# A change to a kernel

A Trainium2 kernel in raw Bass. Each change is traced through the code before it is run; then its result is given, and at the end why.

## The inputs

From the reference program:

~~~python
D_MODEL = 1024
BATCH = 1
SEQ = 256
DEPTH = 2
HEAD_DIM = 64
H_A = 4
H_B = 4
H_C = 4
H_D = 4
N_BRANCH = 4
BRANCH_WIDTH = 4 * HEAD_DIM
N_ALIBI = H_A + H_B
MOBA_BLOCK = 256
MOBA_TOPK = 3
MOBA_Q_CHUNK = 32
NSA_CMP_LEN = 32
NSA_CMP_STRIDE = 16
NSA_CMP_HIDDEN = 4 * HEAD_DIM
NSA_SLC_BLOCK = 64
NSA_TOP_N = 16
NSA_WINDOW = 512
NSA_Q_CHUNK = 64
NSA_FORCE_BONUS = 1.0e4
ATTN_Q_BLOCK = 128
MLA_Q_RANK = 256
MLA_KV_RANK = 128
MLA_NOPE = 64
MLA_ROPE = 32
MLA_V = 64
ROPE_BASE = 10000.0
MEM_LEN = 256
N_MEM_HEADS = 4
D_FF = 2816
N_SUBLAYERS = 4
ALPHA = (2 * DEPTH) ** 0.25
BETA = (8 * DEPTH) ** -0.25
LN_EPS = 1e-5
RMS_EPS = 1e-6
NEG_INF = -1e30
MAX_POS_OFFSET = 4096
N_IN = sum(IN_SPLITS)
FOX_F_OFFSET = 3 * H_A * HEAD_DIM + H_B * HEAD_DIM + 6 * HEAD_DIM + 3 * H_B + 3 * H_C * HEAD_DIM
kernel_name = "hybrid_moba_nsa_fox_mla_deepnorm"
~~~

The reference program's inputs, by name, type and shape:

~~~text
x: float32 [1, 256, 1024]
mem: float32 [1, 256, 1024]
positions: int32 [1, 256]
ln_g: float32 [2, 4, 1024]
ln_b: float32 [2, 4, 1024]
ffn1_w_in: float32 [2, 1024, 5632]
ffn1_w_out: float32 [2, 2816, 1024]
ffn2_w_in: float32 [2, 1024, 5632]
ffn2_w_out: float32 [2, 2816, 1024]
w_in: float32 [2, 1024, 6704]
b_in: float32 [2, 6704]
w_branch: float32 [2, 4, 256, 1024]
w_o: float32 [2, 1024, 1024]
mla_q_norm: float32 [2, 256]
mla_w_uq: float32 [2, 256, 384]
mla_kv_norm: float32 [2, 128]
mla_w_ukv: float32 [2, 128, 512]
nsa_cmp_pos: float32 [2, 2, 32, 64]
nsa_cmp_w1: float32 [2, 2, 2048, 256]
nsa_cmp_w2: float32 [2, 2, 256, 64]
xa_w_q: float32 [2, 1024, 256]
xa_w_kv: float32 [2, 1024, 512]
xa_w_o: float32 [2, 256, 1024]
~~~

## The kernel

This version passes the check below. Parts that the changes do not touch are left out, as marked.

~~~python
from contextlib import ExitStack
import numpy as np
import concourse.bass as bass
from concourse import mybir
F32 = mybir.dt.float32
F32R = mybir.dt.float32r
I32 = mybir.dt.int32
ACT = mybir.ActivationFunctionType
ALU = mybir.AluOpType
AX = mybir.AxisListType
P = 128
D = 1024
S = 256
L = 2
FF = 2816
KT = D // P
TT = S // P
FT = FF // P
HD = 64
NH = 4
CMP = 15
CMPW = 16
WINDOW = 80
# ... lines 24 to 30 left out
WT_SLOTS = 6
AHEAD = WT_SLOTS - 1
A_Q, A_K, A_V, B_Q, B_KC, B_KS, B_VS, B_KW, B_VW, B_G = 0, 256, 512, 768, 1024, 1152, 1216, 1280, 1344, 1408
C_Q, C_K, C_V, C_F, D_CQ, D_CKV, D_KR, G_M = 1420, 1676, 1932, 2188, 2192, 2448, 2576, 2608
# ... lines 35 to 48 stand in the diff
MIXER += [("xk", 0), ("xk", 1), ("xv", 0), ("xv", 1), ("xq", 0), ("xq", 1), ("xo", 0), ("xo", 1)]
FFN_UNITS = 3 * FT
MIX0 = FFN_UNITS
# ... lines 52 to 71 stand in the diff
    if _u[0] == "branch":
        ENDS_UNIT[f"y{_u[1]}_{4 * _u[2] + 3}"] = _n
PA_MID = [n for n in PA if n not in ENDS_UNIT]
PD_MID = [n for n in PD if n not in ENDS_UNIT]
HEADS = [(0, h, "d") for h in range(NH)] + [(1, h, "c") for h in range(NH)] + [(2, h, "a") for h in range(NH)]
CMP_SLOT = len(HEADS)
HEADS += [(3, 0, "cmp")] + [(3, h, kind) for h in range(NH) for kind in ("s", "w")]
NSLOT = len(HEADS)
# ... lines 80 to 106 left out
        at = C_ALIBI + 256 * i
# ... lines 108 to 131 left out
def build(nc, a, out):
    with ExitStack() as ctx:
        def sb(name, shape, dt=F32):
            return ctx.enter_context(nc.sbuf_tensor(name, shape, dt))
        def sem(name):
            return ctx.enter_context(nc.semaphore(name))
# ... lines 138 to 149 left out
        qA, kA, vA = sb("qA", [P, 2, S]), sb("kA", [P, 2, S]), sb("vA", [P, TT, 256])
# ... lines 151 to 153 left out
        blkh, blkl = sb("blkh", [P, 32 * CMPW + WINDOW - CMPW], F32R), sb("blkl", [P, 32 * CMPW + WINDOW - CMPW], F32R)
        hkh, hkl = sb("hkh", [P, 2, CMPW], F32R), sb("hkl", [P, 2, CMPW], F32R)
        hvh, hvl = sb("hvh", [P, 2, NH, 32], F32R), sb("hvl", [P, 2, NH, 32], F32R)
# ... lines 157 to 177 left out
        ps = ctx.enter_context(nc.psum_tensor("ps", [P, 8, 512], F32))
        cqf, sq, rms = gates[:, 0:3, :], gates[:, 3:6, :], gates[:, 6:8, :]
        krt, krs = gates[:, 8, :], gates[:, 9, :]
        hT = gates[:, 14, 0:2 * CMPW].rearrange("p (k c) -> p k c", k=2)
        hx, hu = gates[0:CMPW, 10:12, :], gates[0:CMPW, 12:14, :]
# ... lines 183 to 188 left out
        xq, xk, xv = qA, kA, vA
# ... lines 190 to 195 left out
        units_used = sem("units_used")
        pa_ready, pa_out = sem("pa_ready"), sem("pa_out")
        pd_ready, pd_out = sem("pd_ready"), sem("pd_out")
# ... lines 199 to 202 left out
        tp_ready, xf_done, xT_ready = sem("tp_ready"), sem("xf_done"), sem("xT_ready")
# ... lines 204 to 210 left out
        blk_ready, hu_done, hg_done, hid_ready, gelu_done = (sem(n) for n in ("blk_ready", "hu_done", "hg_done",
# ... lines 212 to 217 left out
        xk_out, xv_out, xq_out = sem("xk_out"), sem("xv_out"), sem("xq_out")
# ... lines 219 to 229 left out
        def col(i):
# ... lines 231 to 299 left out
        def split_views(unit, rslot, w):
            r = raw[:, rslot, :]
            kind = unit[0]
            if kind == "kr":
                s_, d_ = raw_view(unit, rslot), w.rearrange("p (kt n) -> p kt n", kt=KT)
# ... lines 305 to 307 left out
            if kind == "uq":
                s_ = r[:, 0:384].rearrange("p (kh n) -> p kh n", n=96)
                d_ = w[:, 0:512].rearrange("p (kh n) -> p kh n", n=P)
                return [(s_, d_[:, :, 0:96]), (s_[:, :, 80:96], d_[:, :, 96:112]), (s_[:, :, 64:80], d_[:, :, 112:128])]
            if kind == "ukv":
                s_ = r[:, 0:512].rearrange("p (h c n) -> p c h n", h=NH, c=2)
                return [(s_, w[:, 0:512].rearrange("p (c h n) -> p c h n", h=NH, c=2))]
            if kind == "w2":
                s_ = raw_view(unit, rslot)
# ... lines 317 to 328 left out
        def at(l, per_layer, n):
            return l * per_layer + n
        def unit_done(l, j, more=0):
            return units_before(l, j, more) + 1 + WT_SLOTS
        def signal(name):
            return units_used if name in ENDS_UNIT else pa_ready if name in PA else pd_ready
# ... lines 335 to 339 left out
        def free(l, name):
            own = PA if name in PA else PD
            return (pa_out if name in PA else pd_out), at(l, len(own), own.index(name) + 1)
# ... lines 343 to 373 left out
        def _(sp):
# ... lines 375 to 425 left out
        def _(pool):
# ... lines 427 to 461 left out
            def norm(l, s):
# ... lines 463 to 470 left out
                for t in range(TT):
                    pool.tensor_tensor(xb[:, t, :], xb[:, t, :], gb[:, 0, :], ALU.mult).then_inc(x_mul, 1)
                    pool.wait_ge(x_mul, at(l, 4 * TT, TT * s + t + 1))
                    pool.tensor_tensor(xb[:, t, :], xb[:, t, :], gb[:, 1, :], ALU.add).then_inc(x_done, 1)
            with pool.Fori(0, L) as l:
                bl = a["b_in"][l].unsqueeze(0)
                for to, frm, n in ((0, A_V, 256), (256, B_VS, HD), (320, B_VW, HD), (384, C_V, 256)):
                    pool.dma_start(vbias[:, to:to + n], bl[:, frm:frm + n].broadcast_to([P, n])).then_inc(vb_in, 16)
# ... lines 479 to 484 left out
        def turned(t, k):
            return ps[:, (6, 2)[t] + k // 4, P * (k % 4):P * (k % 4) + P]
        def pa_tile(name):
            return ps[:, PA.index(name) % 2, :]
# ... lines 489 to 494 stand in the diff
        def value_tile(kind, h, t):
            if kind == "s":
                return vB[:, t, 0:HD]
            if kind == "w":
                return vB[:, t, HD:2 * HD]
# ... lines 500 to 502 left out
        def _(pe):
            def mm3(o, lh, ll, rh, rl, first, last):
                pe.matmul(o, lh, rh, start=first, stop=False)
                pe.matmul(o, lh, rl, start=False, stop=False)
                return pe.matmul(o, ll, rh, start=False, stop=last)
# ... lines 508 to 515 left out
            def take(l, j, more=0):
                pe.wait_ge(lo_done, units_before(l, j, more) + RAW_SLOTS + 1)
                s_ = j % WT_SLOTS
                return wh[:, s_, :], wl[:, s_, :]
# ... lines 520 to 526 left out
            def feature_tile(o, h_, l_, l, ln=None):
                hv, lv = (w.rearrange("p (kt n) -> p kt n", kt=KT) for w in (h_, l_))
                for k in range(KT):
                    if ln is not None and k % 2 == 0:
                        pe.wait_ge(xT_ready, at(l, 16, 4 * ln + k // 2 + 1))
                    last = mm3(o, hv[:, k, :], lv[:, k, :], xTh[:, k, :], xTl[:, k, :], k == 0, k == KT - 1)
                return last
# ... lines 534 to 550 left out
            def ffn(l, which, j0, ln):
                def hidden(f, j, more=0, ln_=None):
                    h_, l_ = take(l, j, more)
                    pe.wait_ge(gu_out, at(l, 2 * FT, FT * which + f + 1) + more * 2)
                    feature_tile(ps[:, 4 + f % 2, 0:S], h_, l_, l, ln_).then_inc(units_used, 1)
                    h_, l_ = take(l, j + 1, more)
                    feature_tile(ps[:, 4 + f % 2, S:2 * S], h_, l_, l).then_inc(units_used, 1)
                def down_half(f, t, h_, l_):
                    th, tl = (w[:, hidden_slot(f), P * t:P * t + P] for w in (oTh, oTl))
# ... lines 560 to 563 left out
                def down(f, j, more=0):
                    h_, l_ = take(l, j, more)
# ... lines 566 to 622 left out
            def turn(l, n):
# ... lines 624 to 634 left out
            def values(l, n):
                b, h, kind = HEADS[n]
                pair = 2 * b + h // 2
                pe.wait_ge(pt_out, at(l, NSLOT, n + 2))
# ... lines 639 to 647 left out
                if kind in "dca" and h % 2 == 0:
                    pe.wait_ge(o_out, at(l, PAIRS, pair + 1))
# ... lines 650 to 654 left out
            def project(l):
                for n in range(NPROJ):
                    if n in (U_CV, U_AV):
# ... lines 658 to 667 stand in the diff
                        feature_tile(pa_tile(name)[:, 0:S], h_, l_, l, 1 if n == 0 else None).then_inc(signal(name), 1)
                    elif n == U_KR:
                        pe.wait_ge(*free(l, "kr"))
                        feature_tile(pd_tile("kr")[:, 0:S], h_, l_, l).then_inc(signal("kr"), 1)
                    elif n == U_VS:
# ... lines 673 to 683 stand in the diff
                                last = mm3(pd_tile(name)[:, 0:S], h_[:, c0:c0 + P], l_[:, c0:c0 + P],
                                           oTh[:, k, :], oTl[:, k, :], k == 0, k == 1)
                            last.then_inc(signal(name), 1)
                    elif n == U_UKV:
                        for i in range(2):
                            pe.wait_ge(*free(l, f"kn{i}"))
                            mm3(pa_tile(f"kn{i}")[:, 0:S], h_[:, P * i:P * i + P], l_[:, P * i:P * i + P],
                                oTh[:, 2, :], oTl[:, 2, :], True, True).then_inc(signal(f"kn{i}"), 1)
                        for t in range(TT):
# ... lines 693 to 727 stand in the diff
                        for t in range(TT):
# ... lines 729 to 736 stand in the diff
                            last = pe.matmul(pd_tile(f"turn{br}")[:, CMPW * k:CMPW * k + CMPW],
                                             hx[:, br, P * k:P * k + P], ident[0:CMPW, 0:CMPW], start=True, stop=True)
                        last.then_inc(signal(f"turn{br}"), 1)
                    if n == 7:
                        pe.wait_ge(sq_done, at(l, 1, 1))
                        pe.wait_ge(*free(l, "ssq"))
                        o = pa_tile("ssq")
                        for k in range(2):
# ... lines 745 to 751 stand in the diff
                        tri = const[:, C_TRI:C_TRI + S]
# ... lines 753 to 764 stand in the diff
                            pe.wait_ge(*evacuated(l, "av"))
                        if step < NSLOT:
                            scores(l, step)
                        name = f"gate{b}_{i}"
                        pe.wait_ge(*free(l, name))
# ... lines 770 to 775 left out
                        last.then_inc(signal(name), 1)
# ... lines 777 to 782 left out
                    wvh, wvl = (w.rearrange("p (kt n) -> p kt n", kt=2) for w in (h_, l_))
                    for q in range(4):
                        name = f"y{b}_{4 * i + q}"
                        pe.wait_ge(*free(l, name))
                        for k in range(2):
                            s_ = 2 * (b % 2) + k
# ... lines 789 to 797 left out
            def merged_out(l):
                pe.wait_ge(*evacuated(l, f"y3_{KT - 1}"))
                for k in range(KT - 2):
                    h_, l_ = take(l, MIX0 + U_WO + k)
                    pe.wait_ge(z_ready, at(l, KT, k + 1))
                    merged_half(k, 0, h_, l_)
                    merged_half(k, 1, h_, l_).then_inc(units_used, 1)
# ... lines 805 to 808 left out
                merged_half(KT - 2, 1, *parts[0]).then_inc(units_used, 1)
                merged_half(KT - 1, 1, *parts[1]).then_inc(units_used, 1)
            def cross(l):
                j0 = MIX0 + U_X
                pe.wait_ge(memT_ready, KT // 2)
                for i in range(2):
                    h_, l_ = take(l, j0 + i)
                    hv, lv = (w.rearrange("p (kt n) -> p kt n", kt=KT) for w in (h_, l_))
                    for k in range(KT):
                        last = mm3(ps[:, 4, S * i:S * i + S], hv[:, k, :], lv[:, k, :], memTh[:, k, :], memTl[:, k, :],
                                   k == 0, k == KT - 1)
                    last.then_inc(units_used, 1)
                half_units(l, j0 + 2, ps[:, 5, :], memTh, memTl).then_inc(units_used, 1)
# ... lines 822 to 833 stand in the diff
                                         start=True, stop=True)
                    last.then_inc(xs_ready, 1)
                for h in range(NH + 1):
                    if h < NH:
                        pe.wait_ge(xp_ready, at(l, NH, h + 1))
                        if h >= 2:
                            pe.wait_ge(xpt_out, at(l, NH, h - 1))
# ... lines 841 to 846 left out
                    if h >= 1:
                        g = h - 1
                        pe.wait_ge(xpt_out, at(l, NH, g + 1))
# ... lines 850 to 878 left out
        def _(act):
# ... lines 880 to 889 left out
            def ahead(l, j, more=0):
                split_hi(l, j + AHEAD, more)
# ... lines 892 to 895 left out
            def evacuate(l, idx, s=None):
                for t in range(TT):
                    for k in range(KT):
                        if k % 4 == 0:
                            act.wait_ge(tp_ready, at(l, 16, 4 * idx + 2 * t + k // 4 + 1))
                        dst = z[:, k, P * t:P * t + P]
                        if s is None:
                            act.activation(dst, turned(t, k), ACT.Copy).then_inc(xf_done, 1)
                        else:
                            act.activation(dst, turned(t, k), ACT.Identity, bias=col(LNB + 8 * s + k),
                                           scale=col(LNG + 8 * s + k)).then_inc(xf_done, 1)
            def silu(l, f, up, more=0):
# ... lines 908 to 918 stand in the diff
                    for n in range(1, 4):
                        ahead(l, j + n, i)
                    silu(l, 2, j + 1, i)
# ... lines 922 to 969 left out
            def copy_turned(l, n):
                act.wait_ge(pt_ready, at(l, NSLOT, n + 1))
                if HEADS[n][2] == "cmp":
                    act.activation(pcT[:, :], PT_BANK[:, 0:S], ACT.Copy).then_inc(pt_out, 1)
                    return
                if n >= 2:
                    act.wait_ge(pv_done, at(l, NSLOT, n - 1))
                act.activation(pT[:, n % 2, 0:3 * P], PT_BANK[:, 0:3 * P], ACT.Copy).then_inc(pt_out, 1)
            def pair_hi(l, pair):
                act.wait_ge(pv_done, at(l, NSLOT, PAIR_END[pair] + 1))
                s_ = pair % 4
                act.activation(oTh[:, s_, :], o_bank(pair), ACT.Copy).then_inc(o_hi, 1)
            def mixer(l):
                for n in range(NPROJ):
# ... lines 984 to 989 left out
                    if n == 9:
                        src = pa_wait(l, "ssq")
# ... lines 992 to 994 left out
                        act.wait_ge(*evacuated(l, "kr"))
                        act.activation(krs[0:32, :], krt[32:64, :], ACT.Copy).then_inc(kr_shift, 1)
                    if n == 12:
                        act.wait_ge(kr_added, at(l, 1, 1))
                        src = krs[0:32, :].unsqueeze(1).broadcast_to([32, NH, S])
                        act.activation(kD[64:96, :, :], src, ACT.Copy).then_inc(kr_sum, 1)
                        act.activation(kD[96:128, :, :], src, ACT.Copy).then_inc(kr_sum, 1)
                        act.wait_ge(*evacuated(l, "gf"))
# ... lines 1003 to 1006 left out
                        act.activation(fx[:, 3, :, :], fx[:, 2, :, :], ACT.Ln, bias=1.0).then_inc(fx_ln, 1)
                    if n == U_UKV:
                        for i in range(2):
# ... lines 1010 to 1023 stand in the diff
                        act.activation(vcmp[:, :], src[:, 64:128], ACT.Copy).then_inc(pa_out, 1)
                    if MIXER[n - 1][0] == "gate":
                        gate_tanh(l, step - 1)
                    if n == U_WO - 1:
                        for k in range(4):
                            merged_hi(l, k)
                    ahead(l, MIX0 + n)
                    if MIXER[n][0] != "gate":
# ... lines 1032 to 1041 stand in the diff
                        merged_hi(l, 4 + k)
                    ahead(l, MIX0 + U_WO + k)
            def merged_hi(l, k):
                act.wait_ge(y_out, at(l, 3 * KT, 2 * KT + k + 1))
                act.activation(xTh[:, k, :], z[:, k, :], ACT.Copy, scale=0.5).then_inc(zh_done, 1)
            def gate_tanh(l, g):
                b, n = divmod(g, KT)
                src = pa_wait(l, f"gate{b}_{n}")[:, 0:S]
# ... lines 1050 to 1053 left out
                act.activation(gates[:, KT * (b % 2) + n, :], src, ACT.Tanh, bias=col(HALF + BRANCHES[b] * KT + n),
                               scale=0.5).then_inc(pa_out, 1)
            def cross(l):
                j0 = MIX0 + U_X
                normalise(l, 1)
# ... lines 1059 to 1069 stand in the diff
                        if h >= 2:
                            act.wait_ge(xpt_ready, at(l, NH, h - 1))
                        i = h % 2
                        for q in range(TT):
                            last = act.activation(pS[:, i, S * q:S * q + S], ps[:, h, S * q:S * q + S], ACT.Exp,
                                                  bias=stat[:, i, 1, q:q + 1], scale=SCALE, accum_out=stat[:, i, 2, q:q + 1])
                        last.then_inc(xexp, 1)
                    if h >= 1:
                        g = h - 1
                        act.wait_ge(xpt_ready, at(l, NH, g + 1))
                        if g >= 2:
                            act.wait_ge(xo_ready, at(l, NH, g - 1))
                        act.activation(pT[:, g % 2, :], ps[:, 5 + g % 2, :], ACT.Copy).then_inc(xpt_out, 1)
                for k in range(2):
                    act.wait_ge(xo_ready, at(l, NH, 2 * k + 2))
                    act.activation(oTh[:, k, :], ps[:, 7 if k == 0 else 4, 0:S], ACT.Copy).then_inc(xo_hi, 1)
# ... lines 1086 to 1110 left out
        def _(dve):
# ... lines 1112 to 1118 left out
            def ahead(l, j, more=0):
                split_lo(l, j + AHEAD, more)
            def split_act(fh, fl, src):
                dve.tensor_copy(fh, src)
                dve.drain()
                return dve.tensor_tensor(fl, src, fh.bitcast(F32), ALU.subtract)
            def split_x(l, idx, th=xTh, tl=xTl, ready_sem=xT_ready):
                for half in range(2):
# ... lines 1127 to 1136 stand in the diff
                dve.scalar_tensor_tensor(xb[:, t, :], xb[:, t, :], ALPHA, acc, ALU.mult, ALU.add)
            def variance(t):
                dve.drain()
                for c in range(2):
                    dve.bn_stats(bst[:, t, c, :], xb[:, t, 512 * c:512 * c + 512])
                dve.drain()
                dve.bn_aggr(mv[:, t, :], bst[:, t, :, :].rearrange("p c s -> p (c s)"))
                dve.drain()
                dve.tensor_scalar(vare[:, t:t + 1], mv[:, t, 1:2], LN_EPS, None, ALU.add).then_inc(stat_done, 1)
            def norm(l, s, j_end):
# ... lines 1147 to 1149 left out
                dve.wait_ge(units_used, unit_done(l, j_end))
# ... lines 1151 to 1159 left out
            def columns(l):
# ... lines 1161 to 1163 left out
                dve.drain()
                dve.tensor_scalar(cur[:, HALF:HALF + 32], cur[:, GB0:GB0 + 32], 0.5, None, ALU.mult).then_inc(cols_ready, 1)
            def hidden(l, which, f, more=0):
                dve.wait_ge(silu_done, at(l, 2 * FT, FT * which + f + 1) + more * 2)
                p, o = f % 2, hidden_slot(f)
                dve.scalar_tensor_tensor(hf[:, p, :], hs[:, p, :], 0.5, ps[:, 4 + p, 256:512], ALU.mult, ALU.mult)\
                    .then_inc(gu_out, 1)
# ... lines 1171 to 1181 stand in the diff
                    hidden(l, which, f, i)
                    for n in range(1, 4):
                        ahead(l, j + n, i)
                    hidden(l, which, f + 1, i)
# ... lines 1186 to 1192 left out
                ahead(l, j + 1)
                hidden(l, which, FT - 2)
                if which == 0:
                    columns(l)
# ... lines 1197 to 1204 stand in the diff
            def value_out(l, name, dst, b0):
                n = dst.shape[2]
                src = pd_wait(l, name)[:, 0:TT * n].rearrange("p (t n) -> p t n", t=TT)
                bb = vbias[:, b0:b0 + n].unsqueeze(1).broadcast_to([P, TT, n])
                dve.tensor_tensor(dst, src, bb, ALU.add).then_inc(pd_out, 1)
            def softmax_max(l, n):
                b, h, kind = HEADS[n]
                dve.wait_ge(s_ready, at(l, NSLOT, n + 1))
                i = n % 2
                src = S_BANK
                if kind == "cmp":
                    lg = pc[:, :, :, 0:CMPW].rearrange("p q h c -> p (q h) c")
                    tab = const[:, C_CMPB:C_CMPB + 128].rearrange("p (g c) -> p g c", c=CMPW)
                    dve.scalar_tensor_tensor(lg, src[:, 0:128].rearrange("p (g c) -> p g c", c=CMPW), SCALE, tab,
                                             ALU.mult, ALU.add).then_inc(s_out, 1)
                    dve.drain()
                    dve.tensor_reduce(cstat[:, 0, :], lg, AX.X, ALU.max)
                    dve.drain()
# ... lines 1223 to 1270 left out
            def pair_lo(l, pair):
                dve.wait_ge(o_hi, at(l, PAIRS, pair + 1))
                s_ = pair % 4
                dve.tensor_tensor(oTl[:, s_, :], o_bank(pair), oTh[:, s_, :].bitcast(F32), ALU.subtract).then_inc(o_out, 1)
# ... lines 1275 to 1278 left out
            def merge(l, b, tiles, ends):
                for n in tiles:
                    src = pd_wait(l, f"y{b}_{n}")[:, 0:S]
                    g = gates[:, KT * (b % 2) + n, :]
                    dve.wait_ge(*evacuated(l, f"gate{b}_{n}"))
                    dst = z[:, n, :] if b == 0 else g
                    dve.scalar_tensor_tensor(dst, g, 1.0, src, ALU.add, ALU.mult).then_inc(pd_out, 1)
                    if ends:
                        merged_lo(l, n - 4)
                if b:
# ... lines 1289 to 1294 stand in the diff
                        dve.wait_ge(*evacuated(l, "dckv"))
                        dve.tensor_tensor(sq, cqf, cqf, ALU.mult).then_inc(sq_done, 1)
                    if n == 4:
                        src = pd_wait(l, "kr")
                        bcol = col(BIAS["kr"])
                        dve.scalar_tensor_tensor(krt[0:64, :], src[0:64, 0:S], bcol[0:64, :], cs, ALU.add, ALU.mult)
                        dve.tensor_scalar(krt[64:80, :], src[64:80, 0:S], bcol[64:80, :], None, ALU.add).then_inc(pd_out, 1)
                    if n == 6:
                        dve.wait_ge(*evacuated(l, "kc"))
# ... lines 1304 to 1307 left out
                        dve.drain()
# ... lines 1309 to 1313 left out
                    if n == 10:
# ... lines 1315 to 1321 left out
                        split_act(oTh[:, 0:3, :], oTl[:, 0:3, :], cqf).then_inc(cqn_ready, 1)
                        dve.wait_ge(kr_shift, at(l, 1, 1))
                        dve.tensor_tensor(krs[0:32, :], krt[0:32, :], krs[0:32, :], ALU.add).then_inc(kr_added, 1)
                    if n == 7:
                        src = pd_wait(l, "gf")[:, 0:32].rearrange("p (t n) -> p t n", t=TT)
                        dve.tensor_copy(gl[:, :, :], src).then_inc(pd_out, 1)
                        dve.drain()
# ... lines 1329 to 1331 left out
                        dve.drain()
                        dve.tensor_tensor(fx[:, 1, :, :], f, fx[:, 0, :, :], ALU.max).then_inc(fx_abs, 1)
                    if n == 14:
# ... lines 1335 to 1337 left out
                        dve.tensor_tensor(fx[:, 0, :, :], fx[:, 4, :, :], fx[:, 3, :, :], ALU.subtract)
                        dve.drain()
                        for i in range(2):
                            last = dve.tensor_scalar(ls8[:, :, 4 * i:4 * i + 4], fx[:, 0, :, :], 1.0 / SCALE, None, ALU.mult)
# ... lines 1342 to 1396 stand in the diff
                        ahead(l, MIX0 + n)
                        continue
                    if step in PAIR_AT:
                        pair_lo(l, PAIR_AT[step])
                    if step < NSLOT:
                        softmax_max(l, step)
                    ahead(l, MIX0 + n)
                    if step < NSLOT:
                        softmax_norm(l, step)
                    step += 1
# ... lines 1407 to 1417 stand in the diff
                    ahead(l, j0 + i)
                def maxima(h):
                    dve.wait_ge(xs_ready, at(l, NH, h + 1))
                    i = h % 2
                    dve.tensor_reduce(stat[:, i, 0, :], ps[:, h, :].rearrange("p (q k) -> p q k", q=TT), AX.X, ALU.max)
                    dve.drain()
                    dve.tensor_scalar(stat[:, i, 1, :], stat[:, i, 0, :], -SCALE, None, ALU.mult).then_inc(xmax, 1)
                maxima(0)
                ahead(l, j0 + 5)
                for h in range(NH):
                    if h + 1 < NH:
                        maxima(h + 1)
                    dve.wait_ge(xexp, at(l, NH, h + 1))
                    i = h % 2
                    dve.reciprocal(stat[:, i, 3, :], stat[:, i, 2, :])
                    dve.drain()
                    for q in range(TT):
                        last = dve.tensor_scalar(pS[:, i, S * q:S * q + S], pS[:, i, S * q:S * q + S],
                                                 stat[:, i, 3, q:q + 1], None, ALU.mult)
                    last.then_inc(xp_ready, 1)
                for k in range(2):
                    dve.wait_ge(xo_hi, at(l, 2, k + 1))
# ... lines 1440 to 1448 stand in the diff
            dve.sem_inc(pd_out, 2)
            dve.sem_inc(gu_out, 2)
            dve.sem_inc(s_out, 1)
            dve.sem_inc(pt_out, 1)
            dve.sem_inc(o_out, 2)
            dve.sem_inc(x_done, TT)
            dve.drain()
# ... lines 1456 to 1460 left out
            split_x(0, 1, memTh, memTl, memT_ready)
            split_lo(0, 3)
            split_lo(0, 4)
            with dve.Fori(0, L) as l:
# ... lines 1465 to 1470 stand in the diff
                cross(l)
# ... lines 1472 to 1477 stand in the diff
def kernel(**inputs):
    import concourse.bacc as bacc
    from concourse.bass_utils import run_bass_kernel_spmd
# ... lines 1481 to 1492 left out
~~~

## The check

Each version is built for the chip and then run in the instruction-level simulator with its race detector on. The run must end, and the outputs must be finite and agree with the reference within bounds. A version can fail by a data race, a semaphore race, a deadlock, NaN or inf, wrong values, a read of memory that it has not written, or a refusal by the build. The simulator fills memory that was never written with NaN and refuses most reads of bytes that still belong to an earlier tile. The race detector takes semaphore waits and drains, with what follows from them, as order. Queue order serves between TensorE's matmuls and transposes, except in the row-tile case below; on another engine it does not order a compute instruction's write after an earlier compute instruction's read, whatever the distance. It also counts as data races, when nothing orders them, two engines on one PSUM bank and 32-partition quadrant, reads included; two matmuls from different row tiles of one tiling mode into one bank and quadrant; and two Pool instructions in which different Q7 cores both read or both write the same 16 partitions, the cores being counted from each operand's start partition. A wait on an engine's compute instruction covers its earlier compute instructions. Most reads of SBUF or PSUM bytes last written under another tensor's name are refused, padding included.

## Change 1, to the kernel above

~~~diff
--- before.py
+++ after.py
@@ -35,14 +35,16 @@
 BRANCHES = (3, 2, 0, 1)
 PROJ = [("col", D_CQ), ("col", D_CQ + 128), ("col", D_CKV), ("kr",), ("col", B_KC), ("pair", B_KS),
         ("col", B_Q), ("col", B_Q + 128), ("pair", B_VS),
-        ("col", C_Q), ("col", C_Q + 128), ("col", C_K), ("col", C_K + 128), ("half", C_V, 0), ("half", C_V, 1),
-        ("uq", 0), ("uq", 1), ("ukv",)] + [("w1", br, c) for br in range(2) for c in range(4)] + [
-        ("col", A_Q), ("col", A_Q + 128), ("col", A_K), ("col", A_K + 128), ("half", A_V, 0), ("half", A_V, 1),
-        ("w2", 0), ("w2", 1)]
+        ("col", C_Q), ("w1", 0, 0), ("col", C_Q + 128), ("w1", 0, 1), ("col", C_K), ("w1", 0, 2),
+        ("col", C_K + 128), ("w1", 0, 3), ("half", C_V, 0), ("half", C_V, 1), ("w1", 1, 0), ("uq", 0), ("col", A_Q),
+        ("w1", 1, 1), ("uq", 1), ("col", A_Q + 128), ("w1", 1, 2), ("col", A_K), ("w1", 1, 3), ("ukv",),
+        ("col", A_K + 128), ("half", A_V, 0), ("half", A_V, 1)]
 MIXER = list(PROJ)
 AFTER_GATE = {8: (0, 0), 10: (0, 1), 13: (1, 0), 16: (1, 1), 20: (2, 0), 24: (2, 1), 28: (3, 0), 31: (3, 1)}
 for _s in range(4 * KT):
     MIXER += [("gate", *divmod(_s, KT))]
+    if _s == 3:
+        MIXER += [("w2", 0), ("w2", 1)]
     if _s in AFTER_GATE:
         MIXER += [("branch", *AFTER_GATE[_s])]
 MIXER += [("wo", _k) for _k in range(KT)]
@@ -52,20 +54,25 @@
 FFN2_0 = MIX0 + len(MIXER)
 UNITS = FFN2_0 + FFN_UNITS
 assert UNITS % WT_SLOTS == 0 and UNITS % RAW_SLOTS == 0 and WT_SLOTS == 6 and RAW_SLOTS == 3
-PA = ["dcq0", "dcq1", "dckv", "kc", "ks", "bq0", "bq1", "ssq", "cq0", "cq1", "ck0", "ck1", "kn0", "kn1",
-      "aq0", "aq1", "ak0", "ak1", "cmp"] + [f"gate{b}_{n}" for b in range(4) for n in range(KT)]
-PD = ["kr", "gf", "vs", "cv", "q0", "q1", "q2", "q3", "vd0", "vd1", "hid0", "decay", "hid1", "turn0",
-      "turn1", "av"] + [f"y{b}_{n}" for b in range(4) for n in range(KT)]
-MAIN_PA = {0: "dcq0", 1: "dcq1", 2: "dckv", 4: "kc", 5: "ks", 6: "bq0", 7: "bq1", 9: "cq0", 10: "cq1",
-           11: "ck0", 12: "ck1", 26: "aq0", 27: "aq1", 28: "ak0", 29: "ak1"}
-U_KR, U_VS, U_CV, U_UQ, U_UKV, U_W1, U_AV, U_W2 = (PROJ.index(u) for u in (
-    ("kr",), ("pair", B_VS), ("half", C_V, 0), ("uq", 0), ("ukv",), ("w1", 0, 0), ("half", A_V, 0), ("w2", 0)))
+PA = ["dcq0", "dcq1", "dckv", "kc", "ks", "bq0", "bq1", "ssq", "cq0", "cq1", "ck0", "ck1", "aq0", "aq1", "ak0", "kn0",
+      "kn1", "ak1"] + [f"gate0_{n}" for n in range(4)] + ["cmp"] + [f"gate{b}_{n}" for b in range(4) for n in
+                                                                    range(KT) if (b, n) > (0, 3)]
+PD = ["kr", "gf", "vs", "decay", "cv", "q0", "q1", "turn0", "q2", "q3", "vd0", "vd1", "av", "turn1"] + [
+    f"y{b}_{n}" for b in range(4) for n in range(KT)]
+MAIN_PA = {PROJ.index(("col", c)): name for c, name in (
+    (D_CQ, "dcq0"), (D_CQ + 128, "dcq1"), (D_CKV, "dckv"), (B_KC, "kc"), (B_Q, "bq0"), (B_Q + 128, "bq1"),
+    (C_Q, "cq0"), (C_Q + 128, "cq1"), (C_K, "ck0"), (C_K + 128, "ck1"), (A_Q, "aq0"), (A_Q + 128, "aq1"),
+    (A_K, "ak0"), (A_K + 128, "ak1"))} | {PROJ.index(("pair", B_KS)): "ks"}
+U_KR, U_VS, U_CV, U_UQ0, U_UQ1, U_UKV, U_AV, U_W2, U_WO = (MIXER.index(u) for u in (
+    ("kr",), ("pair", B_VS), ("half", C_V, 0), ("uq", 0), ("uq", 1), ("ukv",), ("half", A_V, 0), ("w2", 0), ("wo", 0)))
+U_HID = tuple(PROJ.index(("w1", br, 3)) for br in range(2))
+U_DECAY = U_HID[0]
+U_TURN = (U_HID[0] + 5, len(PROJ) - 1)
 NPROJ = len(PROJ)
-U_WO = NPROJ + 40
 U_X = U_WO + KT
 ENDS_UNIT = {name: n for n, name in MAIN_PA.items()}
-ENDS_UNIT |= {"kr": U_KR, "vs": U_VS, "cv": U_CV + 1, "q1": U_UQ, "q3": U_UQ + 1, "vd1": U_UKV,
-              "hid0": U_W1 + 3, "hid1": U_W1 + 7, "av": U_AV + 1, "cmp": U_W2 + 1}
+ENDS_UNIT |= {"kr": U_KR, "vs": U_VS, "cv": U_CV + 1, "q1": U_UQ0, "q3": U_UQ1, "vd1": U_UKV, "av": U_AV + 1,
+              "cmp": U_W2 + 1}
 for _n, _u in enumerate(MIXER):
     if _u[0] == "gate":
         ENDS_UNIT[f"gate{_u[1]}_{_u[2]}"] = _n
@@ -489,6 +496,8 @@
         def pd_tile(name):
             return ps[:, 2 + PD.index(name) % 2, :]
         S_BANK = ps[:, 4, :]
+        def hidden_bank(br):
+            return ps[:, 4 + br, 0:S]
         PT_BANK = ps[:, 5, :]
         def o_bank(pair):
             return ps[:, 6 + pair % 2, 0:S]
@@ -658,10 +667,8 @@
                         name = "cv" if n == U_CV else "av"
                         pe.wait_ge(*free(l, name))
                         half_units(l, MIX0 + n, pd_tile(name)).then_inc(signal(name), 1)
-                        continue
-                    if n in (U_CV + 1, U_AV + 1):
-                        continue
-                    h_, l_ = take(l, MIX0 + n)
+                    elif n not in (U_CV + 1, U_AV + 1):
+                        h_, l_ = take(l, MIX0 + n)
                     if n in MAIN_PA:
                         name = MAIN_PA[n]
                         pe.wait_ge(*free(l, name))
@@ -673,11 +680,11 @@
                         pe.wait_ge(*free(l, "vs"))
                         o = pd_tile("vs")[:, 0:S].rearrange("p (t n) -> p t n", t=TT)
                         token_tile(o, h_, l_, P).then_inc(signal("vs"), 1)
-                    elif n in (U_UQ, U_UQ + 1):
-                        if n == U_UQ:
+                    elif n in (U_UQ0, U_UQ1):
+                        if n == U_UQ0:
                             pe.wait_ge(cqn_ready, at(l, 1, 1))
                         for h in range(2):
-                            name = f"q{2 * (n - U_UQ) + h}"
+                            name = f"q{2 * (n == U_UQ1) + h}"
                             pe.wait_ge(*free(l, name))
                             for k in range(2):
                                 c0 = 256 * k + P * h
@@ -693,35 +700,16 @@
                             pe.wait_ge(*free(l, f"vd{t}"))
                             mm3(pd_tile(f"vd{t}")[:, 0:S], oTh[:, 2, P * t:P * t + P], oTl[:, 2, P * t:P * t + P],
                                 h_[:, 256:512], l_[:, 256:512], True, True).then_inc(signal(f"vd{t}"), 1)
-                    elif U_W1 <= n < U_W1 + 8:
-                        br, c = divmod(n - U_W1, 4)
-                        name = f"hid{br}"
-                        if c == 0:
-                            pe.wait_ge(*free(l, name))
-                        if n == U_W1:
+                    elif PROJ[n][0] == "w1":
+                        _, br, c = PROJ[n]
+                        if (br, c) == (0, 0):
                             pe.wait_ge(blk_ready, at(l, 1, 1))
                         wvh, wvl = (w.rearrange("p (lp n) -> p lp n", lp=4) for w in (h_, l_))
                         for lp in range(4):
                             b0 = (16 * br + 4 * c + lp) * CMPW
-                            last = mm3(pd_tile(name)[0:WINDOW, 0:S], blkh[:, b0:b0 + WINDOW], blkl[:, b0:b0 + WINDOW],
+                            last = mm3(hidden_bank(br)[0:WINDOW, :], blkh[:, b0:b0 + WINDOW], blkl[:, b0:b0 + WINDOW],
                                        wvh[:, lp, :], wvl[:, lp, :], c == 0 and lp == 0, c == 3 and lp == 3)
                         last.then_inc(units_used, 1)
-                    elif n == U_W2:
-                        pe.wait_ge(hid_ready, at(l, 2, 1))
-                        pe.wait_ge(*free(l, "cmp"))
-                        wvh, wvl = (w[:, 0:256].rearrange("p (kt n) -> p kt n", kt=2) for w in (h_, l_))
-                        for k in range(2):
-                            last = mm3(pa_tile("cmp")[:, 0:CMPW], wvh[:, k, :], wvl[:, k, :], hkh[:, k, :], hkl[:, k, :],
-                                       k == 0, k == 1)
-                        last.then_inc(units_used, 1)
-                    elif n == U_W2 + 1:
-                        pe.wait_ge(hid_ready, at(l, 2, 2))
-                        wvh, wvl = (w[:, 0:256].rearrange("p (kt n) -> p kt n", kt=2) for w in (h_, l_))
-                        for k in range(2):
-                            last = mm3(pa_tile("cmp")[:, 64:128], hvh[:, k, :, :].rearrange("p h c -> p (h c)"),
-                                       hvl[:, k, :, :].rearrange("p h c -> p (h c)"),
-                                       wvh[:, k, 0:HD], wvl[:, k, 0:HD], k == 0, k == 1)
-                        last.then_inc(signal("cmp"), 1)
                     if n == 5:
                         pe.wait_ge(*evacuated(l, "kr"))
                         pe.wait_ge(*free(l, "gf"))
@@ -729,8 +717,8 @@
                             last = pe.matmul(pd_tile("gf")[:, 16 * t:16 * t + 16], krt[64:80, P * t:P * t + P],
                                              ident[64:80, 64:80], start=True, stop=True)
                         last.then_inc(signal("gf"), 1)
-                    if n in (U_W1 + 7, U_W1 + 11):
-                        br = (n - U_W1 - 7) // 4
+                    if n in U_TURN:
+                        br = U_TURN.index(n)
                         pe.wait_ge(gelu_done, at(l, 2, br + 1))
                         pe.wait_ge(*free(l, f"turn{br}"))
                         for k in range(2):
@@ -745,7 +733,7 @@
                             pe.matmul(o[:, 0:S], ones[:, :], sq[:, k, :], start=(k == 0), stop=(k == 1))
                         pe.matmul(o[:, S:2 * S], ones[:, :], sq[:, 2, :], start=True, stop=True)\
                             .then_inc(signal("ssq"), 1)
-                    if n == U_W1 + 3:
+                    if n == U_DECAY:
                         pe.wait_ge(ls_ready, at(l, 1, 1))
                         pe.wait_ge(*free(l, "decay"))
                         o = pd_tile("decay")[0:8, 0:S]
@@ -753,12 +741,29 @@
                         pe.matmul(o, ls8[:, 0, :], tri, start=True, stop=False)
                         pe.matmul(o[:, P:S], ls8[:, 1, :], tri[:, 0:P], start=False, stop=True)\
                             .then_inc(signal("decay"), 1)
+            def compressed(l, i, h_, l_):
+                pe.wait_ge(hid_ready, at(l, 2, i + 1))
+                wvh, wvl = (w[:, 0:256].rearrange("p (kt n) -> p kt n", kt=2) for w in (h_, l_))
+                if i == 0:
+                    pe.wait_ge(*free(l, "cmp"))
+                for k in range(2):
+                    if i == 0:
+                        last = mm3(pa_tile("cmp")[:, 0:CMPW], wvh[:, k, :], wvl[:, k, :], hkh[:, k, :], hkl[:, k, :],
+                                   k == 0, k == 1)
+                    else:
+                        last = mm3(pa_tile("cmp")[:, 64:128], hvh[:, k, :, :].rearrange("p h c -> p (h c)"),
+                                   hvl[:, k, :, :].rearrange("p h c -> p (h c)"),
+                                   wvh[:, k, 0:HD], wvl[:, k, 0:HD], k == 0, k == 1)
+                last.then_inc(units_used, 1)
             def attend(l):
                 pe.wait_ge(kr_sum, at(l, 2, 2))
                 step = 0
                 for n in range(NPROJ, U_WO):
+                    h_, l_ = take(l, MIX0 + n)
+                    if MIXER[n][0] == "w2":
+                        compressed(l, MIXER[n][1], h_, l_)
+                        continue
                     kind, b, i = MIXER[n]
-                    h_, l_ = take(l, MIX0 + n)
                     if kind == "gate":
                         if step == 8:
                             pe.wait_ge(*evacuated(l, "cmp"))
@@ -822,12 +827,11 @@
                 transpose_in(l, 3, xb, 1)
                 for i in range(2):
                     h_, l_ = take(l, j0 + 4 + i)
-                    if i == 0:
-                        pe.wait_ge(xk_out, at(l, 1, 1))
-                    feature_tile(ps[:, 4, S * i:S * i + S], h_, l_, l, 2 if i == 0 else None).then_inc(units_used, 1)
-                pe.wait_ge(xq_out, at(l, 1, 1))
-                pe.wait_ge(xv_out, at(l, 1, 1))
+                    pe.wait_ge((xk_out, xv_out)[i], at(l, 1, 1))
+                    feature_tile(ps[:, 4 + i, 0:S], h_, l_, l, 2 if i == 0 else None).then_inc(units_used, 1)
                 for h in range(NH):
+                    if h % 2 == 0:
+                        pe.wait_ge(xq_out, at(l, 2, h // 2 + 1))
                     r = slice(64 * (h % 2), 64 * (h % 2) + 64)
                     for q in range(TT):
                         last = pe.matmul(ps[:, h, S * q:S * q + S], xq[r, h // 2, P * q:P * q + P], xk[r, h // 2, :],
@@ -908,11 +912,11 @@
                 act.wait_ge(units_used, unit_done(l, up, more))
                 act.activation(hs[:, f % 2, :], ps[:, 4 + f % 2, 0:256], ACT.Silu).then_inc(silu_done, 1)
             def ffn(l, j0):
-                for n in range(3):
+                ahead(l, j0)
+                ahead(l, j0 + 1)
+                silu(l, 0, j0 + 1)
+                for n in range(2, 5):
                     ahead(l, j0 + n)
-                silu(l, 0, j0 + 1)
-                ahead(l, j0 + 3)
-                ahead(l, j0 + 4)
                 def turn(j, i=0):
                     ahead(l, j, i)
                     silu(l, 1, j - 2, i)
@@ -1010,14 +1014,14 @@
                             src = pa_wait(l, f"kn{i}")
                             act.activation(kD[0:64, 2 * i, :], src[0:64, 0:S], ACT.Copy)
                             act.activation(kD[0:64, 2 * i + 1, :], src[64:128, 0:S], ACT.Copy).then_inc(pa_out, 1)
-                    if n in (U_W1 + 5, U_W1 + 9):
-                        br = 0 if n == U_W1 + 5 else 1
+                    if n - 2 in U_HID:
+                        br = U_HID.index(n - 2)
                         act.wait_ge(hu_done, at(l, 2, br + 1))
                         act.activation(hu[:, br, :], hu[:, br, :], ACT.Tanh, scale=0.7978845608028654).then_inc(hg_done, 1)
                     ahead(l, MIX0 + n)
                 step = 0
                 for n in range(NPROJ, U_WO):
-                    if n == NPROJ:
+                    if n == U_W2 + 2:
                         src = pa_wait(l, "cmp")
                         act.activation(kcmp[0:64, 0:CMPW], src[0:64, 0:CMPW], ACT.Copy)
                         act.activation(kcmp[64:128, CMPW:2 * CMPW], src[64:128, 0:CMPW], ACT.Copy)
@@ -1032,10 +1036,10 @@
                         continue
                     if step in PAIR_AT:
                         pair_hi(l, PAIR_AT[step])
+                    if 1 <= step <= NSLOT:
+                        copy_turned(l, step - 1)
                     if step < NSLOT:
                         exp_head(l, step)
-                    if 1 <= step <= NSLOT:
-                        copy_turned(l, step - 1)
                     step += 1
                 for k in range(KT):
                     if k < 4:
@@ -1059,11 +1063,12 @@
                 evacuate(l, 3, 1)
                 act.wait_ge(units_used, unit_done(l, j0 + 1))
                 act.activation(xk[:, :, :].rearrange("p i s -> p (i s)"), ps[:, 4, :], ACT.Copy).then_inc(xk_out, 1)
-                for i in range(5):
+                for i in range(4):
                     ahead(l, j0 + i)
-                act.wait_ge(units_used, unit_done(l, j0 + 5))
-                act.activation(xq[:, :, :].rearrange("p i s -> p (i s)"), ps[:, 4, :], ACT.Copy).then_inc(xq_out, 1)
-                ahead(l, j0 + 5)
+                for i in range(2):
+                    act.wait_ge(units_used, unit_done(l, j0 + 4 + i))
+                    act.activation(xq[:, i, :], ps[:, 4 + i, 0:S], ACT.Copy).then_inc(xq_out, 1)
+                    ahead(l, j0 + 4 + i)
                 for h in range(NH + 1):
                     if h < NH:
                         act.wait_ge(xmax, at(l, NH, h + 1))
@@ -1127,10 +1132,10 @@
                     k = slice(4 * half, 4 * half + 4)
                     dve.wait_ge(xf_done, at(l, 64, 16 * idx + 4 * half + 4))
                     split_act(th[:, k, 0:P], tl[:, k, 0:P], z[:, k, 0:P])
-                    for q in (2 * half, 2 * half + 1):
-                        k = slice(2 * q, 2 * q + 2)
-                        dve.wait_ge(xf_done, at(l, 64, 16 * idx + KT + 2 * q + 2))
-                        split_act(th[:, k, P:S], tl[:, k, P:S], z[:, k, P:S]).then_inc(ready_sem, 1)
+                for q in range(KT // 2):
+                    k = slice(2 * q, 2 * q + 2)
+                    dve.wait_ge(xf_done, at(l, 64, 16 * idx + KT + 2 * q + 2))
+                    split_act(th[:, k, P:S], tl[:, k, P:S], z[:, k, P:S]).then_inc(ready_sem, 1)
             def residual(l, s, t):
                 dve.wait_ge(x_done, at(l, 4 * TT, TT * s + t + 1))
                 acc = ps[:, 2 * t:2 * t + 2, :].rearrange("p a b -> p (a b)")
@@ -1171,11 +1176,11 @@
                 dve.drain()
                 split_act(oTh[:, o, :], oTl[:, o, :], hf[:, p, :]).then_inc(hT_ready, 1)
             def ffn(l, which, j0):
-                for n in range(3):
+                ahead(l, j0)
+                ahead(l, j0 + 1)
+                hidden(l, which, 0)
+                for n in range(2, 5):
                     ahead(l, j0 + n)
-                hidden(l, which, 0)
-                ahead(l, j0 + 3)
-                ahead(l, j0 + 4)
                 def turn(j, i=0):
                     f = 1 + (j - j0 - 5) // 3
                     ahead(l, j, i)
@@ -1197,8 +1202,8 @@
                 ahead(l, j + 2)
                 ahead(l, j + 3)
                 hidden(l, which, FT - 1)
-                for n in range(4, 7):
-                    ahead(l, j + n)
+                ahead(l, j + 4)
+                ahead(l, j + 5)
             def pd_wait(l, name):
                 dve.wait_ge(*ready(l, name))
                 return pd_tile(name)
@@ -1289,6 +1294,17 @@
                     dve.drain()
                     for n in tiles:
                         dve.tensor_tensor(z[:, n, :], z[:, n, :], gates[:, KT * (b % 2) + n, :], ALU.add).then_inc(y_out, 1)
+            def compression_split(l, br):
+                src = pd_wait(l, f"turn{br}")[:, 0:2 * CMPW]
+                dve.tensor_scalar(hT[:, :, :].rearrange("p k c -> p (k c)"), src, 0.5, None, ALU.mult).then_inc(pd_out, 1)
+                dve.drain()
+                if br == 0:
+                    split_act(hkh[:, :, :], hkl[:, :, :], hT).then_inc(hid_ready, 1)
+                else:
+                    for k in range(2):
+                        s_ = hT[:, k, :].unsqueeze(1).broadcast_to([P, NH, CMPW])
+                        last = split_act(hvh[:, k, :, 0:CMPW], hvl[:, k, :, 0:CMPW], s_)
+                    last.then_inc(hid_ready, 1)
             def mixer(l):
                 for n in range(NPROJ):
                     if n == 3:
@@ -1342,55 +1358,47 @@
                         last.then_inc(ls_ready, 1)
                     if n == U_CV + 2:
                         value_out(l, "cv", vC[:, :, :], 384)
-                    if n in (U_UQ, U_UQ + 1):
-                        for h in (2 * (n - U_UQ), 2 * (n - U_UQ) + 1):
+                    if n == U_TURN[0] + 1:
+                        compression_split(l, 0)
+                    if n in (U_UQ0, U_UQ1):
+                        for h in (0, 1) if n == U_UQ0 else (2, 3):
                             src = pd_wait(l, f"q{h}")[:, 0:S]
                             dve.tensor_tensor(qD[:, h, :], src, csq[:, :], ALU.mult).then_inc(pd_out, 1)
                     if n == U_UKV:
                         for t in range(TT):
                             src = pd_wait(l, f"vd{t}")[:, 0:S]
                             dve.tensor_copy(vD[:, t, :], src).then_inc(pd_out, 1)
-                    if n in (U_W1 + 4, U_W1 + 8):
-                        br = 0 if n == U_W1 + 4 else 1
-                        src = pd_wait(l, f"hid{br}")
-                        dve.tensor_copy(hx[:, br, :], src[0:CMPW, 0:S]).then_inc(pd_out, 1)
+                    if n - 1 in U_HID:
+                        br = U_HID.index(n - 1)
+                        dve.wait_ge(units_used, unit_done(l, MIX0 + U_HID[br]))
+                        dve.tensor_copy(hx[:, br, :], hidden_bank(br)[0:CMPW, :])
                         dve.drain()
                         dve.tensor_tensor(hu[:, br, :], hx[:, br, :], hx[:, br, :], ALU.mult)
                         dve.drain()
                         dve.tensor_scalar(hu[:, br, :], hu[:, br, :], 0.044715, 1.0, ALU.mult, ALU.add)
                         dve.drain()
                         dve.tensor_tensor(hu[:, br, :], hu[:, br, :], hx[:, br, :], ALU.mult).then_inc(hu_done, 1)
-                    if n == U_W1 + 5:
+                    if n == U_DECAY + 1:
                         src = pd_wait(l, "decay")[0:8, 0:S]
                         for h in range(NH):
                             sel = const[0:8, C_SEL + h:C_SEL + 13 + h]
                             dve.tensor_scalar(lq[:, h, :], src, sel[:, 0:1], sel[:, 4:5], ALU.mult, ALU.add)
                             last = dve.tensor_scalar(rk[:, h, :], src, sel[:, 8:9], sel[:, 12:13], ALU.mult, ALU.add)
                         last.then_inc(pd_out, 1)
-                    if n in (U_W1 + 6, U_W1 + 10):
-                        br = 0 if n == U_W1 + 6 else 1
+                    if n - 3 in U_HID:
+                        br = U_HID.index(n - 3)
                         dve.wait_ge(hg_done, at(l, 2, br + 1))
                         dve.scalar_tensor_tensor(hx[:, br, :], hu[:, br, :], 1.0, hx[:, br, :], ALU.add, ALU.mult)\
                             .then_inc(gelu_done, 1)
-                    if n in (U_W1 + 9, U_W1 + 13):
-                        br = (n - U_W1 - 9) // 4
-                        src = pd_wait(l, f"turn{br}")[:, 0:2 * CMPW]
-                        dve.tensor_scalar(hT[:, :, :].rearrange("p k c -> p (k c)"), src, 0.5, None, ALU.mult)\
-                            .then_inc(pd_out, 1)
-                        dve.drain()
-                        src = hT[:, :, :]
-                        if br == 0:
-                            split_act(hkh[:, :, :], hkl[:, :, :], src).then_inc(hid_ready, 1)
-                        else:
-                            for k in range(2):
-                                s_ = src[:, k, :].unsqueeze(1).broadcast_to([P, NH, CMPW])
-                                last = split_act(hvh[:, k, :, 0:CMPW], hvl[:, k, :, 0:CMPW], s_)
-                            last.then_inc(hid_ready, 1)
-                    if n == U_AV + 2:
-                        value_out(l, "av", vA[:, :, :], 0)
                     ahead(l, MIX0 + n)
                 step = 0
                 for n in range(NPROJ, U_WO):
+                    if n == NPROJ:
+                        value_out(l, "av", vA[:, :, :], 0)
+                        compression_split(l, 1)
+                    if MIXER[n][0] == "w2":
+                        ahead(l, MIX0 + n)
+                        continue
                     kind, b, i = MIXER[n]
                     if kind == "branch":
                         merge(l, b, range(4 * i, 4 * i + 4), n == U_WO - 1)
@@ -1407,11 +1415,13 @@
                 for k in range(KT):
                     if k < 4:
                         merged_lo(l, 4 + k)
-                    ahead(l, MIX0 + U_WO + k)
+                    if k < KT - 1:
+                        ahead(l, MIX0 + U_WO + k)
             def cross(l):
                 j0 = MIX0 + U_X
                 norm(l, 1, j0 - 1)
                 split_x(l, 3)
+                ahead(l, j0 - 1)
                 dve.wait_ge(units_used, unit_done(l, j0 + 3))
                 dve.tensor_copy(xv[:, :, :].rearrange("p t n -> p (t n)"), ps[:, 5, :]).then_inc(xv_out, 1)
                 for i in range(5):
@@ -1440,9 +1450,9 @@
                     dve.tensor_tensor(oTl[:, k, :], ps[:, 7 if k == 0 else 4, 0:S], oTh[:, k, :].bitcast(F32),
                                       ALU.subtract).then_inc(xo_out, 1)
                 ahead(l, j0 + 6)
-                ahead(l, j0 + 7)
                 norm(l, 2, j0 + 7)
                 split_x(l, 4)
+                ahead(l, j0 + 7)
             dve.memset(eps_rms[:, :], RMS_EPS)
             dve.sem_inc(lo_done, RAW_SLOTS)
             dve.sem_inc(pa_out, 2)
@@ -1465,6 +1475,7 @@
                 ffn(l, 0, 0)
                 norm(l, 0, FFN_UNITS - 1)
                 split_x(l, 2)
+                ahead(l, FFN_UNITS - 1)
                 dve.wait_ge(vb_in, at(l, 64, 64))
                 dve.wait_ge(const_in, 16)
                 mixer(l)
@@ -1472,6 +1483,7 @@
                 ffn(l, 1, FFN2_0)
                 norm(l, 3, UNITS - 1)
                 split_x(l, 5)
+                ahead(l, UNITS - 1)
 _INPUTS = ("x", "mem", "positions", "ln_g", "ln_b", "ffn1_w_in", "ffn1_w_out", "ffn2_w_in", "ffn2_w_out", "w_in",
            "b_in", "w_branch", "w_o", "mla_q_norm", "mla_w_uq", "mla_kv_norm", "mla_w_ukv", "nsa_cmp_pos",
            "nsa_cmp_w1", "nsa_cmp_w2", "xa_w_q", "xa_w_kv", "xa_w_o")
~~~

### Trace

1. The hunks in order.
- Tables: `w1` units interleaved into PROJ, `w2` moved behind gate step 3, PA, PD and MAIN_PA reordered, `hid0`/`hid1` dropped from PD.
- `hidden_bank(br)` is PSUM bank 4 or 5.
- PE `project`: fall-through for half units, `w1` into the new banks, `turn` and `decay` moved; `compressed` runs inside `attend`.
- PE and ACT cross: `xq` halves in banks 4 and 5, two `xq_out` increments.
- ACT: FFN order, tanh points, `cmp` evacuation, `copy_turned` before `exp_head`.
- DVE: `split_x` order, FFN order, compression points, last `ahead` of a phase moved behind `split_x`.

2. Unit numbers. PROJ becomes: 0–8 as before; cq0 9, w1 10, cq1 11, w1 12, ck0 13, w1 14, ck1 15, w1 16, cv 17–18, w1 19, uq0 20, aq0 21, w1 22, uq1 23, aq1 24, w1 25, ak0 26, w1 27, ukv 28, ak1 29, av 30–31. So NPROJ = 32, gates at 32–35, `w2` at 36–37, U_WO = 74 as before (34 + 40). UNITS is unchanged. U_HID = (16, 27), U_DECAY = 16, U_TURN = (21, 31). Unit 31 is U_AV+1, which now falls through, so turn1 is issued.

3. Does PA order match PE issue? ssq after unit 7; cq0, cq1, ck0, ck1, aq0, aq1, ak0 at index 14, kn0 15, kn1 16, ak1 17, gate0_0–3 at 18–21, cmp 22. PE issues exactly so. ACT takes kn at n = 28 and cmp at n = U_W2+2 = 38, after `gate_tanh(l, 3)` at n = 36 (MIXER[35] is a gate). The plain PA evacuations are in lines 984–989, left out; nothing printed contradicts the order. Each unit raises `units_used` once, both `w2` units included.

4. PD: kr 0, gf 1, vs 2, decay 3, cv 4, q0 5, q1 6, turn0 7, q2 8, q3 9, vd0 10, vd1 11, av 12, turn1 13; length 46, even, so bank parity holds in layer 1. DVE takes decay at 17, cv at 19, q0/q1 at 20, turn0 at 22, q2/q3 at 23, vd at 28, av then turn1 at NPROJ: the same order. q3 waits for turn0's evacuation at DVE n = 22, which waits only for PE unit 21. No cycle.

5. Could the GELU chain hang? DVE n = 17 waits unit 16 used, raises `hu_done`; ACT n = 18 raises `hg_done`; DVE n = 19 raises `gelu_done`; PE needs it after unit 21. Second: 28, 29, 30, and PE after unit 31. `ahead(n)` fills unit n+5 and waits for unit n-1, so PE has units through 21 once `ahead(16)` has run, before any of these waits. Decay after unit 16 needs `ls_ready` from DVE n = 14, which needs `fx_ln` from ACT n = 12: both earlier. `blk_ready` is now needed at unit 10 instead of 18; its increment is in left-out lines. The kc work stands under DVE n == 6.

6. Banks 4 and 5. Previous readers are FFN `silu` and `hidden`; PE unit 0 waits `xT_ready`, which DVE raises after its last `hidden`. Then does a score overwrite bank 4 while DVE reads hid0? PE waits `gelu_done` 2 after unit 31, and DVE's copies of both banks precede it, so bank 4 (scores) and bank 5 (PT) are free. The long accumulation in bank 4 is interleaved with starts in banks 0–3 only; the Trainium skill's PSUM page limits what `first_mm` clears to one bank, so the sum survives.

7. Suspicion: `scores(l, 0)` precedes the wait `free(gate0_0)`; is kD complete? ak1 (17) waited for index 15, kn0, evacuated, giving heads 0 and 1. kn1 is covered by gate0_0 (index 18 needs 16), before `scores(l, 1)`; only heads 2 and 3 need it. qD and vD: turn1 (13) waited for vd1. rk and lq came at DVE 17. A heads start at step 8, with the waits on `cmp` and `av`; ak1 is covered by gate0_1.

8. `compressed`: i = 0 waits `free(cmp)`, hence gate0_2 gone from bank 0. i = 1 waits `hid_ready` 2, raised by DVE at n = 32 before `ahead(32)`. gate0_5 (24) waits for cmp. ACT rows 10–14 of `gates`, aliasing hx, hu and hT, are written only from step 10 on, after PE's `hid_ready` 2; hT's second write follows drains.

9. `copy_turned(step-1)` before `exp_head(step)`: it waits for PE turn(step-1), needing DVE's norm of step-1, needing exp of step-1, done one step earlier. The calls of turn in PE are left out, but no printed line makes turn(step-1) need exp(step). The cmp case at step 13 is the same. A cycle does not appear.

10. `split_x`: both t = 0 halves at xf 4 and 8, then q = 0..3 at xf 10, 12, 14, 16. ACT evacuates t = 0 first, then t = 1, so the waits are in order. Four `xT_ready` increments, each covering the earlier t = 0 splits.

11. Moved aheads. `ahead(FFN_UNITS-1)` splits unit 70, mixer unit 4; units 0–3 are ready without it and `xT_ready` precedes it. `ahead(j0-1)` gives unit j0+4, which PE takes after j0..j0+3 and the transposes; DVE's norm waits only for unit j0-1. ACT's `ahead(j0+2)` needs raw space freed by that split, but comes after `evacuate(l, 3, 1)`, on which `split_x` depends. j0+7 and UNITS-1 go likewise. FFN start: `ahead(j0+2)` waits for unit j0+1, as silu does.

12. Cross: unit j0+4 waits `xk_out` (bank 4), j0+5 waits `xv_out` (bank 5). `xq_out` counts 2 a layer; h = 0 waits 1, h = 2 waits 2, matching `xq[r, h // 2]`. PT's bank 5 is written after h = 3, hence after ACT read it. DVE's `ahead(j0+4)` waits for ACT's, which follows xq half 0; PE reaches that with units already split.

13. Weighing: no fault stands. The riskiest new access is kD read by step 0 with only kn0 guaranteed, closed by `free(l, "ak1")` and, for kn1, by `free` of gate0_0. The residue is in unseen lines: `blk_ready` and ACT's plain evacuations. The forecast is a pass.

Verdict before the run: it passes the check (chance of passing: 83 in 100).

### Result

The version passed the check.

## Why change 1 passed

A near version deadlocked:

~~~text
DeadlockException: Deadlock detected!
simulate(): machine quiescent with 20 timeline(s) still parked — deadlock:
  Core 0: PE waits for DVE, DVE waits for PE.
  The program has branches, so an instruction said to be still to come may never run.
  Core 0: PE is stuck at I-2813 (Matmult, kernel.py:620): s_out (Sem154) is 1 and must be >= 2. DVE I-8967 (ISA, kernel.py:1239) would add 1, but comes 13 instructions after I-7493, where DVE is stuck; 20 more instructions would add to it.
  Core 0: DVE is
~~~

From that version to this one:

~~~diff
--- before.py
+++ after.py
@@ -668,8 +668,6 @@
                         pe.wait_ge(*free(l, name))
                         half_units(l, MIX0 + n, pd_tile(name)).then_inc(signal(name), 1)
-                        continue
-                    if n in (U_CV + 1, U_AV + 1):
-                        continue
-                    h_, l_ = take(l, MIX0 + n)
+                    elif n not in (U_CV + 1, U_AV + 1):
+                        h_, l_ = take(l, MIX0 + n)
                     if n in MAIN_PA:
                         name = MAIN_PA[n]
~~~

The easiest place to break was the last projection unit. The new `PROJ` ends with the `("half", A_V, …)` pair, so `U_TURN = (U_HID[0] + 5, len(PROJ) - 1)` gives 21 and 31, and 31 is also `U_AV + 1`. The second `turn` is issued under `if n in U_TURN:`, further down the same loop body. The line that keeps it reachable is `elif n not in (U_CV + 1, U_AV + 1):`, which skips only `take` for the second half of a pair.

The near version instead had `if n in (U_CV + 1, U_AV + 1):` with `continue`. In the earlier kernel that was harmless, since its turns sat at units 25 and 29. With the new table it drops turn1's matmuls and their `pd_ready` increment. DVE then parks, likely at I-7493, in `compression_split(l, 1)` on `pd_wait(l, f"turn{br}")`, before its first `softmax_max`. PE runs on into the heads and stops at I-2813 because `s_out` is 1, the value left by `dve.sem_inc(s_out, 1)`, and needs 2; I-8967, 13 instructions behind the parked DVE, would add it. The rule comes from the code: the matmuls that raise a waited count must be issued. The message shows the two parked engines.

The trace in hindsight. The forecast was right. Step 2 decided it: unit 31 "now falls through, so turn1 is issued", and steps 4 and 5 place DVE's use after it. Step 13 named kD as the riskiest access; the near run shows the skipped turn1 was the live danger. Steps 3, 5 and 9 rested partly on left-out lines: ACT's plain evacuations, `blk_ready` and PE's `turn`. The pass settles those for the simulator; the chip is not run.

To carry over. When units are reordered in a table-driven loop, check every `continue` against the new indices: a side task keyed to an index may land on a unit whose body is skipped, and its waiter then hangs.
